# A change to a kernel

A Trainium2 kernel in raw Bass. Each change is traced through the code before it is run; then its result is given, and at the end why.

## The inputs

From the reference program:

~~~python
D_MODEL = 1024
BATCH = 1
SEQ = 256
DEPTH = 1
ATTN_HEADS = 8
ATTN_HEAD_DIM = 64
ATTN_WIDTH = ATTN_HEADS * ATTN_HEAD_DIM
MOBA_BLOCK = 256
MOBA_TOP_K = 3
Q_BLOCK = 128
MLSTM_HEADS = 4
MLSTM_HEAD_DIM = 128
MLSTM_WIDTH = MLSTM_HEADS * MLSTM_HEAD_DIM
MLSTM_CHUNK = 128
CONV_WIDTH = 4
FFN_HIDDEN = -(-8 * D_MODEL // (3 * 256)) * 256
NORM_EPS = 1e-6
IN_SPLITS = (ATTN_WIDTH, ATTN_WIDTH, ATTN_WIDTH,
             MLSTM_WIDTH, MLSTM_WIDTH, MLSTM_WIDTH, MLSTM_WIDTH,
             MLSTM_HEADS, MLSTM_HEADS, D_MODEL, D_MODEL)
IN_WIDTH = sum(IN_SPLITS)
kernel_name = 'hybrid_moba_mlstm_swiglu'
_drawn_inputs = setup_inputs
def setup_inputs(seed: int = 0) -> dict:
    key = jax.random.key(seed)
    ks = jax.random.split(key, 16)
    f32 = jnp.float32
    nrm = lambda k, shp: jax.random.normal(k, shp, f32)
    return {
        'x': nrm(ks[0], (BATCH, SEQ, D_MODEL)),
        'mix_norm_g': 1.0 + 0.02 * nrm(ks[1], (DEPTH, D_MODEL)),
        'w_in': nrm(ks[2], (DEPTH, D_MODEL, IN_WIDTH)) * D_MODEL ** -0.5,
        'conv_qk': nrm(ks[3], (DEPTH, CONV_WIDTH, 2 * MLSTM_WIDTH)) * CONV_WIDTH ** -0.5,
        'b_igate': 0.1 * nrm(ks[4], (DEPTH, MLSTM_HEADS)),
        'b_fgate': jnp.linspace(3.0, 6.0, MLSTM_HEADS, dtype=f32)[None, :] + 0.1 * nrm(ks[5], (DEPTH, MLSTM_HEADS)),
        'mlstm_norm_g': 1.0 + 0.02 * nrm(ks[6], (DEPTH, MLSTM_WIDTH)),
        'w_out_attn': nrm(ks[7], (DEPTH, ATTN_WIDTH, D_MODEL)) * ATTN_WIDTH ** -0.5,
        'w_out_mlstm': nrm(ks[8], (DEPTH, MLSTM_WIDTH, D_MODEL)) * MLSTM_WIDTH ** -0.5,
        'w_o': nrm(ks[9], (DEPTH, D_MODEL, D_MODEL)) * D_MODEL ** -0.5,
        'ffn_norm_g': 1.0 + 0.02 * nrm(ks[10], (DEPTH, D_MODEL)),
        'w_ffn_gate': nrm(ks[11], (DEPTH, D_MODEL, FFN_HIDDEN)) * D_MODEL ** -0.5,
        'w_ffn_up': nrm(ks[12], (DEPTH, D_MODEL, FFN_HIDDEN)) * D_MODEL ** -0.5,
        'w_ffn_down': nrm(ks[13], (DEPTH, FFN_HIDDEN, D_MODEL)) * FFN_HIDDEN ** -0.5,
        'final_norm_g': 1.0 + 0.02 * nrm(ks[14], (D_MODEL,)),
    }
def setup_inputs(seed=0):
    import zlib
    import numpy as np
    out = dict(_drawn_inputs(seed))
    spreads = {}
    factors = {'mix_norm_g': 2.738,
     'b_igate': 64.0,
     'mlstm_norm_g': 5.43,
     'ffn_norm_g': 4.402,
     'final_norm_g': 8.265}
    for name, (base, spread) in spreads.items():
        noise = np.random.default_rng([zlib.crc32(name.encode()), seed]).standard_normal(out[name].shape)
        drawn = base * np.exp(spread * noise) if base else spread * noise
        out[name] = jnp.asarray(drawn.astype(out[name].dtype))
    for name, factor in factors.items():
        out[name] = (out[name] * factor).astype(out[name].dtype)
    return out
~~~

## The kernel

This version passes the check below. Parts that the changes do not touch are left out, as marked.

~~~python
from contextlib import ExitStack
import concourse.bass as bass
from concourse import mybir
ALU = mybir.AluOpType
ACT = mybir.ActivationFunctionType
F32 = mybir.dt.float32
F32R = mybir.dt.float32r
BF16 = mybir.dt.bfloat16
P = 128
S = 256
T = S // P
D = 1024
KT = D // P
H_A, D_A = 8, 64
H_M, D_M = 4, 128
W_A, W_M = H_A * D_A, H_M * D_M
CONV = 4
F = 2816
EPS = 1e-6
MASKED = -1e30
LOWEST = -3.0e38
Q_A, K_A, V_A = 0, W_A, 2 * W_A
Q_M = 3 * W_A
K_M, V_M, O_M = Q_M + W_M, Q_M + 2 * W_M, Q_M + 3 * W_M
I_M = Q_M + 4 * W_M
G_A = I_M + 2 * H_M
G_M = G_A + D
CH = 2048
RAW = 3
RING = 6
BLOCKS = [Q_M, K_M, Q_A, K_A, V_A, V_M, O_M, G_A, G_A + 512, G_M, G_M + 512]
FEATURE_MAJOR = 4
GATES = 7
NB = len(BLOCKS)
C_OUT = 2 * NB
C_WO = C_OUT + 4
C_FFN = C_WO + 4
FG = F // 256
FIRST = 0
HALVES = (slice(0, D // 2), slice(D // 2, D))
WARM = 32
AHEAD = 4
def slot_of(c):
    return c % RING
def build(nc, x, mix_norm_g, w_in, conv_qk, b_igate, b_fgate, mlstm_norm_g, w_out_attn,
          w_out_mlstm, w_o, ffn_norm_g, w_ffn_gate, w_ffn_up, w_ffn_down, final_norm_g, out):
    x_d = x[0].rearrange("(t p) n -> p t n", p=P)
    out_d = out[0].rearrange("(t p) n -> p t n", p=P)
    w_in_k = w_in[0].rearrange("(k p) n -> p k n", p=P)
    wo_k = w_o[0].rearrange("(k p) n -> p k n", p=P)
    woa_k = w_out_attn[0].rearrange("(k p) n -> p k n", p=P)
    wom_k = w_out_mlstm[0].rearrange("(k p) n -> p k n", p=P)
    gate_k = w_ffn_gate[0].rearrange("(k p) n -> p k n", p=P)
    up_k = w_ffn_up[0].rearrange("(k p) n -> p k n", p=P)
    down_k = w_ffn_down[0].rearrange("(k p) n -> p k n", p=P)
    with ExitStack() as ctx:
        def sb(name, shape, dt=F32):
            return ctx.enter_context(nc.sbuf_tensor(name, shape, dt))
        def sem(name):
            return ctx.enter_context(nc.semaphore(name))
        w_raw = sb("w_raw", [P, RAW, CH])
        w_hi = sb("w_hi", [P, RING, CH], F32R)
        w_lo = sb("w_lo", [P, RING, CH], F32R)
        hT_hi = sb("hT_hi", [P, KT, S], F32R)
        hT_lo = sb("hT_lo", [P, KT, S], F32R)
        yT_hi = sb("yT_hi", [P, 8, S], F32R)
        yT_lo = sb("yT_lo", [P, 8, S], F32R)
# ... lines 68 to 76 left out
        ident = sb("ident", [P, P])
# ... lines 78 to 97 left out
        rb_t = region_b[:, :].rearrange("p (t n) -> p t n", t=T)
        qk_m = region_a[:, :].rearrange("p (f n) -> p f n", f=8)
        qk_a = region_b[:, :].rearrange("p (f n) -> p f n", f=8)
        hid = region_a[:, 0:1024].rearrange("p (s n) -> p s n", s=2)
# ... lines 102 to 119 left out
        pp = ctx.enter_context(nc.psum_tensor("pp", [P, 4, 512], F32))
        pa = ctx.enter_context(nc.psum_tensor("pa", [P, 4, 512], F32))
# ... lines 122 to 129 left out
        chunk_loaded = [sem(f"chunk_loaded{s}") for s in range(RAW)]
        hi_ready = sem("hi_ready")
        lo_ready = sem("lo_ready")
        chunk_used = sem("chunk_used")
# ... lines 134 to 153 left out
        hT_lo_set = sem("hT_lo_set")
# ... lines 155 to 195 left out
        m_hi_set = sem("m_hi_set")
        m_lo_set = sem("m_lo_set")
        wo_half = sem("wo_half")
        x2_ready = sem("x2_ready")
        silu_f_done = sem("silu_f_done")
        hid_turned = sem("hid_turned")
        prod_done = sem("prod_done")
        a_hi_set = sem("a_hi_set")
        a_lo_set = sem("a_lo_set")
        ffn_out_done = sem("ffn_out_done")
        x3_ready = sem("x3_ready")
        gained = sem("gained")
        out00_ready, out01_ready, out10_ready, out11_ready = (sem(f"out{n}_ready") for n in ("00", "01", "10", "11"))
# ... lines 209 to 211 left out
        def chunk_source(c):
            if c < C_OUT:
                b, h = divmod(c, 2)
                if b < FEATURE_MAJOR or b >= GATES:
                    return w_in_k[:, :, BLOCKS[b] + 256 * h:BLOCKS[b] + 256 * (h + 1)]
                return w_in_k[:, 4 * h:4 * h + 4, BLOCKS[b]:BLOCKS[b] + 512]
            if c < C_WO:
                n, m = divmod(c - C_OUT, 2)
                return (woa_k, wom_k)[m][:, :, 512 * n:512 * (n + 1)]
            if c < C_FFN:
                h, n = divmod(c - C_WO, 2)
                return wo_k[:, 4 * h:4 * h + 4, 512 * n:512 * (n + 1)]
            return (gate_k, up_k)[c - C_FFN][:, :, 0:256]
        def as_source(ap, src):
            return ap.rearrange("p (k n) -> p k n", n=src.shape[-1])
        @block.sync
        def _(sp):
            def load(c, src):
                if c >= RAW:
                    sp.wait_ge(lo_ready, c - RAW + 1)
                if c == RAW:
                    sp.wait_ge(first_half_lo, 1)
                if c == 0:
                    sp.dma_start(as_source(w_raw[:, 0, 0:CH // 2], src), src[:, 0:4]).then_inc(first_half_loaded, 16)
                    sp.dma_start(as_source(w_raw[:, 0, CH // 2:CH], src), src[:, 4:8]).then_inc(chunk_loaded[0], 16)
                else:
                    sp.dma_start(as_source(w_raw[:, c % RAW, :], src), src).then_inc(chunk_loaded[c % RAW], 16)
            sp.dma_start(x_t[:, 0], x_d[:, 0]).then_inc(x_loaded[0], 16)
            sp.dma_start(x_t[:, 1], x_d[:, 1]).then_inc(x_loaded[1], 16)
            sp.dma_start(gain_mix, mix_norm_g[0:1, :].to_broadcast([P, D])).then_inc(gmix_loaded, 16)
            for c in range(C_FFN + 2):
                load(c, chunk_source(c))
                if c == 0:
                    sp.dma_start(vec_rows[0:4, :], mlstm_norm_g.rearrange("a (h p) -> (a h) p", p=P)).then_inc(vec_loaded, 16)
                    sp.dma_start(vec_rows[4:36, :], conv_qk.rearrange("a j (f p) -> (a j f) p", p=P)).then_inc(vec_loaded, 16)
                    with nc.allow_non_contiguous_dma(reason="four biases"):
                        sp.dma_start(b_if[:, 0:1], b_igate.rearrange("a h -> h a")).then_inc(bif_loaded, 16)
                        sp.dma_start(b_if[:, 1:2], b_fgate.rearrange("a h -> h a")).then_inc(bif_loaded, 16)
                if c == 1:
                    with nc.allow_non_contiguous_dma(reason="eight gate columns"):
                        sp.dma_start(wif_raw, w_in_k[:, :, I_M:I_M + 2 * H_M]).then_inc(wif_loaded, 16)
                if c == 25:
                    sp.wait_ge(prob_turned, H_A // 2)
                    sp.dma_start(x_sb[:, :].rearrange("p (t n) -> p t n", t=T), x_d).then_inc(x_reloaded, 16)
                    sp.wait_ge(pv_done, H_A // 2)
                    sp.dma_start(gain_ffn, ffn_norm_g[0:1, :].to_broadcast([P, D])).then_inc(gain_ffn_loaded, 16)
                    sp.wait_ge(num_done, H_M)
                    sp.dma_start(gain_fin, final_norm_g.rearrange("(a n) -> a n", a=1).to_broadcast([P, D])
                                 ).then_inc(gain_fin_loaded, 16)
            with sp.Fori(0, (FG - 1) // 2) as i:
                for j in range(2):
                    c = C_FFN + 2 + 3 * j
                    srcs = (gate_k[:, :, bass.ds(i * 512 + 256 * (1 + j), 256)],
                            up_k[:, :, bass.ds(i * 512 + 256 * (1 + j), 256)],
                            down_k[:, bass.ds(i * 4 + 2 * j, 2), :])
                    for r, src in enumerate(srcs):
                        slot = (c + r) % RAW
                        sp.wait_ge(lo_ready, i * 6 + (c + r - RAW + 1))
                        n = 1024 if r == 2 else 256
                        sp.dma_start(w_raw[:, slot, :].rearrange("p (k n) -> p k n", n=n), src
                                     ).then_inc(chunk_loaded[slot], 16)
            c = C_FFN + 2 + 3 * (FG - 1)
            load(c, down_k[:, 2 * (FG - 1):2 * FG, :])
            for ready, t, h in ((out00_ready, 0, 0), (out01_ready, 0, 1), (out10_ready, 1, 0)):
                sp.wait_ge(ready, 1)
                sp.dma_start(out_d[:, t, HALVES[h]], rb_t[:, t, HALVES[h]]).then_inc(stored, 16)
            sp.wait_ge(stored, 16 * 4)
        @block.gpsimd
        def _(pool):
            steps = [0]
            def link(ins):
                steps[0] += 1
                ins.then_inc(pool_step, 1)
                pool.wait_ge(pool_step, steps[0])
            def rsqrt(n):
                pool.wait_ge(sumsq_done, 2 * n + 1)
                link(nc.gpsimd.tensor_scalar(meansq[:, n:n + 1], sumsq[:, 2 * n:2 * n + 1], EPS, None, ALU.add))
                pool.wait_ge(sumsq_done, 2 * n + 2)
                link(nc.gpsimd.tensor_tensor(meansq[:, n:n + 1], meansq[:, n:n + 1],
                                             sumsq[:, 2 * n + 1:2 * n + 2], ALU.add))
                nc.gpsimd.tensor_tensor(rstd[:, n:n + 1], meansq[:, n:n + 1], minus_half[:, 0:1],
                                        ALU.pow).then_inc(rstd_done, 1)
            nc.gpsimd.memset(minus_half[:, :], -0.5).then_inc(squares_warm, 1)
            link(nc.gpsimd.memset(ident[:, :], 0.0))
            nc.gpsimd.affine_select(out=ident[:, :], in_=ident[:, :], compare_op=ALU.not_equal, fill=1.0,
                                    base=0, pattern=[[-1, P]], channel_multiplier=1).then_inc(ident_set, 1)
            nc.gpsimd.memset(wif_pad, 0.0).then_inc(wif_zeroed, 1)
            for t in range(T):
                rsqrt(t)
            pool.wait_ge(first_half_hi, 1)
            nc.gpsimd.tensor_tensor(w_lo[:, 0, 0:CH // 2], w_raw[:, 0, 0:CH // 2],
                                    w_hi[:, 0, 0:CH // 2].bitcast(F32), ALU.subtract).then_inc(first_half_lo, 1)
            nc.gpsimd.memset(row_one, 1.0).then_inc(ones_set, 1)
            link(nc.gpsimd.memset(sel, 0.0))
            link(nc.gpsimd.affine_select(out=sel.rearrange("p (h n) -> p h n", h=H_M),
                                    in_=sel.rearrange("p (h n) -> p h n", h=H_M),
                                    compare_op=ALU.not_equal, fill=-1.0, base=0,
                                    pattern=[[-1, H_M], [0, P]], channel_multiplier=1))
            nc.gpsimd.affine_select(out=sel.rearrange("p (h n) -> p h n", h=H_M),
                                    in_=sel.rearrange("p (h n) -> p h n", h=H_M),
                                    compare_op=ALU.not_equal, fill=-1.0, base=-32,
                                    pattern=[[-1, H_M], [0, P]], channel_multiplier=1).then_inc(sel_set, 1)
            link(nc.gpsimd.iota(dist[:, 0:128], pattern=[[1, 128]], base=0, channel_multiplier=-1,
                                allow_small_or_imprecise_dtypes=True))
            link(nc.gpsimd.iota(dist[:, 128:384], pattern=[[1, 256]], base=-128, channel_multiplier=-1,
                                allow_small_or_imprecise_dtypes=True))
            for h in range(H_A):
                slope = 2.0 ** (-8.0 * (h + 1) / H_A)
                ins = nc.gpsimd.tensor_scalar(alibi[:, h, :], dist, slope * D_A ** 0.5, None, ALU.mult)
            link(ins)
            for lo in (0, 256):
                part = alibi[:, :, lo:lo + 128]
                nc.gpsimd.affine_select(out=part, in_=part, compare_op=ALU.is_ge, fill=MASKED, base=0,
                                        pattern=[[0, H_A], [-1, 128]], channel_multiplier=1
                                        ).then_inc(alibi_set, 1)
            pool.wait_ge(w_exp_done, 2 * H_M)
            for lo in (0, 256):
                part = wm[:, :, lo:lo + 128]
                nc.gpsimd.affine_select(out=part, in_=part, compare_op=ALU.is_ge, fill=0.0, base=0,
                                        pattern=[[0, H_M], [1, 128]], channel_multiplier=-1
                                        ).then_inc(w_masked, 1)
            pool.wait_ge(var_set, H_M)
            link(nc.gpsimd.tensor_scalar(lnv[:, :], mv[:, :, 1], EPS, None, ALU.add))
            nc.gpsimd.tensor_tensor(lnr[:, :], lnv[:, :], minus_half[:, :], ALU.pow).then_inc(lnr_set, 1)
            for n in range(2, 6):
                rsqrt(n)
        @block.scalar
        def _(act):
            def split_hi(c):
                act.wait_ge(chunk_loaded[c % RAW], 16 * (c // RAW + 1))
                if c >= RING:
                    act.wait_ge(chunk_used, c - RING + 1)
                nc.scalar.activation(w_hi[:, slot_of(c), :], w_raw[:, c % RAW, :], ACT.Copy).then_inc(hi_ready, 1)
            def square(n, h, wait, value):
                act.wait_ge(wait, value)
                if n:
                    act.wait_ge(sumsq_done, 2 * n + h - 1)
                half = slice(512 * h, 512 * (h + 1))
                nc.scalar.activation(o_sb[:, half], x_t[:, n % 2, half], ACT.Square, scale=D ** -0.5,
                                     accum_out=sumsq[:, 2 * n + h:2 * n + h + 1]).then_inc(sumsq_done, 1)
            def turn_hi(e, t, banks, which=(0, 1)):
                for b in which:
                    act.wait_ge(turned, 2 * e + b + 1)
                    nc.scalar.activation(hT_hi[:, 4 * b:4 * b + 4, t * P:(t + 1) * P],
                                         banks[b].rearrange("p (k n) -> p k n", k=4), ACT.Copy).then_inc(hT_hi_set, 1)
            def tap3(c):
                b, h = divmod(c, 2)
                act.wait_ge(chunk_used, c + 1)
                if c == 0:
                    act.wait_ge(vcol_set, 1)
                for f in range(2):
                    ft = 4 * b + 2 * h + f
                    col = 4 + 3 * 8 + ft
                    ins = nc.scalar.activation(qk_m[:, ft, :], pp[:, 2 * (b % 2) + h, f * S:(f + 1) * S],
                                               ACT.Copy, scale=vcol[:, col:col + 1])
                ins.then_inc(tap3_done, 1)
            def copy_qk(c):
                b, h = divmod(c, 2)
                act.wait_ge(chunk_used, c + 1)
                ft = 4 * (b - 2) + 2 * h
                nc.scalar.activation(qk_a[:, ft:ft + 2, :],
                                     pp[:, 2 * (b % 2) + h, :].rearrange("p (f n) -> p f n", f=2),
                                     ACT.Copy).then_inc(proj_free[b % 2], 1)
            def read_gate(c):
                b, h = divmod(c, 2)
                act.wait_ge(chunk_used, c + 1)
                n = 2 * ((b - GATES) % 2) + h
                nc.scalar.activation((region_a, region_b)[(b - GATES) // 2][:, 512 * n:512 * (n + 1)],
                                     pp[:, 2 * (b % 2) + h, :], ACT.Sigmoid).then_inc(proj_free[b % 2], 1)
            def merged_hi(j):
                act.wait_ge(merged, j + 1)
                nc.scalar.activation(hT_hi[:, 2 * j:2 * j + 2, :], qk_m[:, 2 * j:2 * j + 2, :], ACT.Copy
                                     ).then_inc(m_hi_set, 1)
            def read_block(b, dst, func):
                for t in range(T):
                    if t == 0:
                        act.wait_ge(tile0_done, b - FEATURE_MAJOR + 1)
                    else:
                        act.wait_ge(chunk_used, 2 * b + 2)
                    nc.scalar.activation(dst(t), pp[:, 2 * (b % 2) + t, :], func).then_inc(proj_free[b % 2], 1)
            def softmax_exp(p):
                act.wait_ge(nsmax_set, p + 1)
                for e in range(2):
                    for lo, hi, q in ((0, 128, 0), (128, 384, 1)):
                        n = 4 * p + 2 * e + q
                        part = prob[:, p % 2, e, lo:hi]
                        ins = nc.scalar.activation(part, part, ACT.Exp, bias=nsmax[:, n:n + 1],
                                                   scale=D_A ** -0.5, accum_out=ssum[:, n:n + 1])
                ins.then_inc(exp_done, 1)
            def copy_pT(p):
                act.wait_ge(prob_turned, p + 1)
                if p:
                    act.wait_ge(pv_done, p)
                else:
                    act.wait_ge(m_spread, 1)
                for e in range(2):
                    ins = nc.scalar.activation(pT[:, e, :], pa[:, 2 + e, 0:384], ACT.Copy)
                ins.then_inc(pT_set, 1)
            def ya_hi(p):
                act.wait_ge(pv_done, p + 1)
                nc.scalar.activation(yT_hi[:, p, :], pa[:, 0, 0:S], ACT.Copy).then_inc(ya_hi_set, 1)
# ... lines 413 to 511 left out
            square(3, 0, x2_ready, 3)
            split_hi(C_FFN + 3)
            square(3, 1, x2_ready, 4)
            turn_hi(3, 1, (pp[:, 0, :], pp[:, 1, :]))
            split_hi(C_FFN + 4)
            split_hi(C_FFN + 5)
            act.wait_ge(chunk_used, C_FFN + 1)
            nc.scalar.activation(hid[:, 0, :], pa[:, 2, :], ACT.Silu).then_inc(silu_f_done, 1)
            split_hi(C_FFN + 6)
            act.wait_ge(hid_turned, 1)
            nc.scalar.activation(yT_hi[:, 0:2, :], pa[:, 2, :].rearrange("p (f n) -> p f n", f=2), ACT.Copy
                                 ).then_inc(a_hi_set, 1)
            split_hi(C_FFN + 7)
            def hidden(i, g):
                act.wait_ge(chunk_used, i * 6 + (C_FFN + 3 * g))
                if i is not FIRST:
                    act.wait_ge(a_lo_set, i * 2 + (g - 1))
                nc.scalar.activation(hid[:, g % 2, :], pa[:, g % 2, :], ACT.Silu).then_inc(silu_f_done, 1)
                act.wait_ge(prod_done, i * 2 + g + 1)
                if i is not FIRST:
                    act.wait_ge(chunk_used, i * 6 + (C_FFN + 3 * g - 1))
                nc.scalar.activation(yT_hi[:, 2 * (g % 2):2 * (g % 2) + 2, :],
                                     hid[:, g % 2, :].rearrange("p (f n) -> p f n", f=2), ACT.Copy
                                     ).then_inc(a_hi_set, 1)
            hidden(FIRST, 1)
            with act.Fori(1, (FG - 1) // 2) as i:
                for j in range(2):
                    c = C_FFN + 2 + 3 * j
                    for r in range(3):
                        act.wait_ge(chunk_loaded[(c + r) % RAW], i * 32 + 16 * ((c + r) // RAW + 1))
                        act.wait_ge(chunk_used, i * 6 + (c + r - RING + 1))
                        nc.scalar.activation(w_hi[:, slot_of(c + r), :], w_raw[:, (c + r) % RAW, :], ACT.Copy
                                             ).then_inc(hi_ready, 1)
                    hidden(i, j)
            split_hi(C_FFN + 2 + 3 * (FG - 1))
            hidden((FG - 1) // 2, 0)
# ... lines 548 to 559 left out
            act.wait_ge(out11_ready, 1)
            act.dma_start(out_d[:, 1, HALVES[1]], rb_t[:, 1, HALVES[1]]).then_inc(stored, 16)
        @block.vector
        def _(dve):
            steps = [0]
            def link(ins):
                steps[0] += 1
                ins.then_inc(dve_step, 1)
                dve.wait_ge(dve_step, steps[0])
            def split_lo(c):
                dve.wait_ge(hi_ready, c + 1)
                nc.vector.tensor_tensor(w_lo[:, slot_of(c), :], w_raw[:, c % RAW, :],
                                        w_hi[:, slot_of(c), :].bitcast(F32), ALU.subtract).then_inc(lo_ready, 1)
            def turn_lo(e, t, banks):
                for b, bank in enumerate(banks):
                    dve.wait_ge(hT_hi_set, 2 * e + b + 1)
                    part = (slice(None), slice(4 * b, 4 * b + 4), slice(t * P, (t + 1) * P))
                    nc.vector.tensor_tensor(hT_lo[part], bank.rearrange("p (k n) -> p k n", k=4),
                                            hT_hi[part].bitcast(F32), ALU.subtract).then_inc(hT_lo_set, 1)
            def conv(c):
                b, h = divmod(c, 2)
# ... lines 581 to 592 left out
            def score_w(h):
                dve.wait_ge(qk_m_done, h + 1)
                if h == 0:
                    dve.wait_ge(w_masked, 2)
                nc.vector.scalar_tensor_tensor(out=wm[:, h, :], in0=pa[:, h % 2, 0:384], scalar=D_M ** -0.5,
                                               in1=wm[:, h, :], op0=ALU.mult, op1=ALU.mult).then_inc(w_ready, 1)
            def score_max(p):
                dve.wait_ge(alibi_set, 2)
# ... lines 601 to 614 left out
            def prob_scale(p):
                dve.wait_ge(exp_done, p + 1)
                link(nc.vector.reciprocal(sinv[:, 4 * p:4 * p + 4], ssum[:, 4 * p:4 * p + 4]))
                for e in range(2):
                    for lo, hi, q in ((0, 128, 0), (128, 384, 1)):
                        n = 4 * p + 2 * e + q
                        part = prob[:, p % 2, e, lo:hi]
                        ins = nc.vector.tensor_scalar(part, part, sinv[:, n:n + 1], None, ALU.mult)
                ins.then_inc(prob_ready, 1)
            def ya_lo(p):
                dve.wait_ge(ya_hi_set, p + 1)
                nc.vector.tensor_tensor(yT_lo[:, p, :], pa[:, 0, 0:S], yT_hi[:, p, :].bitcast(F32),
                                        ALU.subtract).then_inc(ya_lo_set, 1)
# ... lines 628 to 651 left out
            def merge_attention(n):
                if n == 0:
                    dve.wait_ge(proj_free[0], 10)
                    dve.wait_ge(proj_free[1], 8)
                dve.wait_ge(chunk_used, C_OUT + 2 * n + 1)
                part = region_a[:, 1024 * n:1024 * (n + 1)]
                nc.vector.tensor_tensor(part, (pa, pp)[n][:, 0:2, :].rearrange("p b n -> p (b n)"), part, ALU.mult)
            def merge_mlstm(n):
                dve.wait_ge(chunk_used, C_OUT + 2 * n + 2)
                for b in range(2):
                    part = slice(512 * (2 * n + b), 512 * (2 * n + b + 1))
                    link(nc.vector.tensor_tensor(region_b[:, part], (pa, pp)[n][:, 2 + b, :], region_b[:, part],
                                                 ALU.mult))
                    nc.vector.tensor_tensor(region_a[:, part], region_a[:, part], region_b[:, part], ALU.add
                                            ).then_inc(merged, 1)
            def merged_lo(j):
                dve.wait_ge(m_hi_set, j + 1)
                nc.vector.tensor_tensor(hT_lo[:, 2 * j:2 * j + 2, :], qk_m[:, 2 * j:2 * j + 2, :],
                                        hT_hi[:, 2 * j:2 * j + 2, :].bitcast(F32), ALU.subtract
                                        ).then_inc(m_lo_set, 1)
            def residual(t, n, bank, done, value, ready):
                half = slice(512 * n, 512 * (n + 1))
                dve.wait_ge(done, value)
                nc.vector.tensor_tensor(x_t[:, t, half], bank, x_t[:, t, half], ALU.add).then_inc(ready, 1)
            def norm(n, gain):
                t = n % 2
                dve.wait_ge(rstd_done, n + 1)
                for h in range(2):
                    half = slice(512 * h, 512 * (h + 1))
                    nc.vector.scalar_tensor_tensor(out=rb_t[:, t, half], in0=x_t[:, t, half],
                                                   scalar=rstd[:, n:n + 1], in1=gain[:, half],
                                                   op0=ALU.mult, op1=ALU.mult).then_inc(normed, 1)
# ... lines 684 to 813 left out
            residual(1, 1, pp[:, 3, :], chunk_used, C_WO + 4, x2_ready)
            norm(3, gain_ffn)
            turn_lo(3, 1, (pp[:, 0, :], pp[:, 1, :]))
            split_lo(C_FFN + 3)
            split_lo(C_FFN + 4)
            split_lo(C_FFN + 5)
            dve.wait_ge(silu_f_done, 1)
            dve.wait_ge(chunk_used, C_FFN + 2)
            nc.vector.tensor_tensor(hid[:, 0, :], pa[:, 0, :], hid[:, 0, :], ALU.mult).then_inc(prod_done, 1)
            split_lo(C_FFN + 6)
            dve.wait_ge(a_hi_set, 1)
            nc.vector.tensor_tensor(yT_lo[:, 0:2, :], pa[:, 2, :].rearrange("p (f n) -> p f n", f=2),
                                    yT_hi[:, 0:2, :].bitcast(F32), ALU.subtract).then_inc(a_lo_set, 1)
            split_lo(C_FFN + 7)
            def hidden(i, g):
                dve.wait_ge(silu_f_done, i * 2 + g + 1)
                dve.wait_ge(chunk_used, i * 6 + (C_FFN + 3 * g + 1))
                nc.vector.tensor_tensor(hid[:, g % 2, :], pa[:, 2 + g % 2, :], hid[:, g % 2, :], ALU.mult
                                        ).then_inc(prod_done, 1)
                dve.wait_ge(a_hi_set, i * 2 + g + 1)
                part = (slice(None), slice(2 * (g % 2), 2 * (g % 2) + 2), slice(None))
                nc.vector.tensor_tensor(yT_lo[part], hid[:, g % 2, :].rearrange("p (f n) -> p f n", f=2),
                                        yT_hi[part].bitcast(F32), ALU.subtract).then_inc(a_lo_set, 1)
            hidden(FIRST, 1)
            with dve.Fori(1, (FG - 1) // 2) as i:
                for j in range(2):
                    c = C_FFN + 2 + 3 * j
                    for r in range(3):
                        dve.wait_ge(hi_ready, i * 6 + (c + r + 1))
                        nc.vector.tensor_tensor(w_lo[:, slot_of(c + r), :], w_raw[:, (c + r) % RAW, :],
                                                w_hi[:, slot_of(c + r), :].bitcast(F32), ALU.subtract
                                                ).then_inc(lo_ready, 1)
                    hidden(i, j)
            split_lo(C_FFN + 2 + 3 * (FG - 1))
            hidden((FG - 1) // 2, 0)
            dve.wait_ge(gain_fin_loaded, 16)
            for n in range(2):
                residual(0, n, pp[:, n, :], ffn_out_done, n + 1, x3_ready)
            def out_gain(t, half):
                nc.vector.tensor_tensor(rb_t[:, t, half], x_t[:, t, half], gain_fin[:, half], ALU.mult
                                        ).then_inc(gained, 1)
            def out_norm(t, half, ready):
                dve.wait_ge(rstd_done, 5 + t)
                nc.vector.scalar_tensor_tensor(out=rb_t[:, t, half], in0=x_t[:, t, half],
                                               scalar=rstd[:, 4 + t:5 + t], in1=gain_fin[:, half],
                                               op0=ALU.mult, op1=ALU.mult).then_inc(ready, 1)
            dve.wait_ge(x3_ready, 1)
            out_gain(0, HALVES[0])
# ... lines 862 to 868 left out
        def _(pe):
            mm = nc.tensor.matmul
            def feature_chunk(c, bank):
                s = slot_of(c)
                hi, lo = w_hi[:, s, :], w_lo[:, s, :]
                for f in range(2):
                    o = bank[:, f * S:(f + 1) * S]
                    for k in range(KT):
                        w = slice(k * 256 + f * P, k * 256 + (f + 1) * P)
                        mm(o, hi[:, w], hT_hi[:, k, :], start=(k == 0), stop=False)
                        mm(o, hi[:, w], hT_lo[:, k, :], start=False, stop=False)
                        ins = mm(o, lo[:, w], hT_hi[:, k, :], start=False, stop=(k == KT - 1))
                return ins
            def token_product(o, aT_hi, aT_lo, k, t, w, s, start, stop):
                tok = slice(t * P, (t + 1) * P)
                mm(o, aT_hi[:, k, tok], w_hi[:, s, w], start=start, stop=False)
                mm(o, aT_lo[:, k, tok], w_hi[:, s, w], start=False, stop=False)
                return mm(o, aT_hi[:, k, tok], w_lo[:, s, w], start=False, stop=stop)
            def turn(src, banks, halves=None):
                for b, bank in enumerate(banks):
                    if halves is not None:
                        pe.wait_ge(normed, halves + b + 1)
                    for k in range(4):
                        n = 4 * b + k
                        ins = nc.tensor.transpose(bank[:, k * P:(k + 1) * P], src[:, n * P:(n + 1) * P], ident[:, :])
                    ins.then_inc(turned, 1)
# ... lines 895 to 901 left out
            def gates():
                pe.wait_ge(wif_hi_set, 2)
                pe.wait_ge(wif_lo_set, 1)
                for k in range(KT):
                    mm(pa[0:100, 0, 0:S], wif[:, k, :], hT_hi[:, k, :], start=(k == 0), stop=False)
                    ins = mm(pa[0:100, 0, 0:S], wif[:, k, :], hT_lo[:, k, :], start=False, stop=(k == KT - 1))
                ins.then_inc(gates_done, 1)
# ... lines 909 to 922 left out
            def mlstm_scores(h):
                if h == 0:
                    pe.wait_ge(silu_done, 4)
                    pe.wait_ge(rcol_set, 1)
                if h >= 2:
                    pe.wait_ge(w_ready, h - 1)
                q, k = qk_m[:, h, :], qk_m[:, H_M + h, :]
                mm(pa[:, h % 2, 0:S], k[:, 0:P], q, start=True, stop=True)
                mm(pa[:, h % 2, S:384], k[:, P:S], q[:, P:S], start=True, stop=True).then_inc(qk_m_done, 1)
# ... lines 932 to 945 left out
            def prob_turn(p):
                pe.wait_ge(prob_ready, p + 1)
                pe.wait_ge(scores_read, min(2 * p + 4, H_A))
                if p == 3:
                    pe.wait_ge(pT_set, 3)
                for e in range(2):
                    for n in range(3):
                        ins = nc.tensor.transpose(pa[:, 2 + e, n * P:(n + 1) * P],
                                                  prob[:, p % 2, e, n * P:(n + 1) * P], ident[:, :])
                ins.then_inc(prob_turned, 1)
# ... lines 956 to 968 left out
            def numerators(h):
                if h == 0:
                    pe.wait_ge(w_ready, H_M)
                    pe.wait_ge(v_ml_set, 1)
                    pe.wait_ge(proj_free[1], 4)
                else:
                    pe.wait_ge(num_read, h)
                n = D_M + 1
                mm(pa[:, 1, 0:n], wm[:, h, 0:P], vm[:, 0, h, :], start=True, stop=True)
                mm(pa[:, 1, n:2 * n], wm[:, h, P:S], vm[:, 0, h, :], start=True, stop=False)
                mm(pa[:, 1, n:2 * n], wm[:, h, S:384], vm[:, 1, h, :], start=False, stop=True).then_inc(num_done, 1)
            def ym_turn():
                pe.wait_ge(y_normed, 1)
                pe.wait_ge(pT_set, 4)
                for b in range(2):
                    for f in range(2):
                        for t in range(T):
                            h = 2 * b + f
                            ins = nc.tensor.transpose(pa[:, 2 + b, f * S + t * P:f * S + (t + 1) * P],
                                                      o_t[:, t, h * D_M:(h + 1) * D_M], ident[:, :])
                    ins.then_inc(ym_turned, 1)
# ... lines 990 to 1058 left out
            for n in range(2):
                banks = (pa, pp)[n]
                for m in range(2):
# ... lines 1062 to 1071 left out
                    s = slot_of(c)
                    pe.wait_ge(lo_ready, c + 1)
                    for f in range(4):
                        o = banks[:, 2 * m + f // 2, (f % 2) * S:(f % 2 + 1) * S]
                        for k in range(4):
# ... lines 1077 to 1079 left out
                            ins = mm(o, w_lo[:, s, w], yT_hi[:, 4 * m + k, :], start=False, stop=(k == 3))
                    ins.then_inc(chunk_used, 1)
            for t in range(T):
                for h in range(2):
# ... lines 1084 to 1087 left out
                    for n in range(2):
                        c = C_WO + 2 * h + n
                        pe.wait_ge(lo_ready, c + 1)
                        for k in range(4):
                            ins = token_product((pa, pp)[t][:, 2 + n, :], hT_hi, hT_lo, 4 * h + k, t,
                                                slice(512 * k, 512 * (k + 1)), slot_of(c),
                                                h == 0 and k == 0, h == 1 and k == 3)
                        if t == 1:
                            ins.then_inc(chunk_used, 1)
                        elif h == 1:
                            ins.then_inc(wo_half, 1)
            for t in range(T):
                pe.wait_ge(hT_lo_set, 6 + 2 * t)
                for r in range(2):
                    pe.wait_ge(lo_ready, C_FFN + r + 1)
                    for k in range(KT):
                        ins = token_product(pa[:, 2 - 2 * r, t * 256:(t + 1) * 256], hT_hi, hT_lo, k, t,
                                            slice(256 * k, 256 * (k + 1)), slot_of(C_FFN + r),
                                            k == 0, k == KT - 1)
                        if t == 0 and r == 1 and k == 1:
                            turn(rb_t[:, 1], (pp[:, 0, :], pp[:, 1, :]), 6)
                    if t == 1:
                        ins.then_inc(chunk_used, 1)
            def down(a, s, t, k, start, stop):
                for n in range(2):
                    ins = token_product(pp[:, 2 * t + n, :], yT_hi, yT_lo, 2 * a + k, t,
                                        slice(1024 * k + 512 * n, 1024 * k + 512 * (n + 1)), s, start, stop)
                return ins
            def group(i, g):
                start = i is FIRST and g == 1
                c = C_FFN + 3 * g - 1
                for r in range(2):
                    pe.wait_ge(lo_ready, i * 6 + (c + r + 1))
                    if not start:
                        pe.wait_ge((silu_f_done, prod_done)[r], i * 2 + (g - 1))
                    feature_chunk(c + r, pa[:, 2 * r + g % 2, :]).then_inc(chunk_used, 1)
                    if start and r == 0:
                        pe.wait_ge(prod_done, 1)
                        for f in range(2):
                            for t in range(T):
                                ins = nc.tensor.transpose(
                                    pa[:, 2, f * S + t * P:f * S + (t + 1) * P],
                                    hid[:, 0, t * 256 + f * P:t * 256 + (f + 1) * P], ident[:, :])
                        ins.then_inc(hid_turned, 1)
                pe.wait_ge(lo_ready, i * 6 + (c + 3))
                pe.wait_ge(a_lo_set, i * 2 + g)
                for t in range(T):
                    for k in range(2):
                        ins = down((g - 1) % 2, slot_of(c + 2), t, k, start and k == 0, False)
                ins.then_inc(chunk_used, 1)
            group(FIRST, 1)
            group(FIRST, 2)
            with pe.Fori(1, (FG - 1) // 2) as i:
                group(i, 1)
                group(i, 2)
            c = C_FFN + 2 + 3 * (FG - 1)
            pe.wait_ge(lo_ready, c + 1)
            pe.wait_ge(a_lo_set, FG)
            for t in range(T):
                for n in range(2):
# ... lines 1148 to 1152 left out
_INS = ['x', 'mix_norm_g', 'w_in', 'conv_qk', 'b_igate', 'b_fgate', 'mlstm_norm_g', 'w_out_attn',
        'w_out_mlstm', 'w_o', 'ffn_norm_g', 'w_ffn_gate', 'w_ffn_up', 'w_ffn_down', 'final_norm_g']
def kernel(**inputs):
# ... lines 1156 to 1160 left out
    for name in _INS:
        a = np.ascontiguousarray(inputs[name])
        arrays[f"in_{name}"] = a
        args.append(nc.dram_tensor(f"in_{name}", a.shape, mybir.dt.from_np(a.dtype), kind="ExternalInput").ap())
    args.append(nc.dram_tensor("out_x", (1, S, D), F32, kind="ExternalOutput").ap())
# ... lines 1166 to 1168 left out
~~~

## The check

Each version is built for the chip and then run in the instruction-level simulator with its race detector on. The run must end, and the outputs must be finite and agree with the reference within bounds. A version can fail by a data race, a semaphore race, a deadlock, NaN or inf, wrong values, a read of memory that it has not written, or a refusal by the build. The simulator fills memory that was never written with NaN and refuses most reads of bytes that still belong to an earlier tile.

## Change 1, to the kernel above

~~~diff
--- before.py
+++ after.py
@@ -36,12 +36,17 @@
 C_WO = C_OUT + 4
 C_FFN = C_WO + 4
 FG = F // 256
+LAST = C_FFN + 2 + 3 * (FG - 1)
 FIRST = 0
 HALVES = (slice(0, D // 2), slice(D // 2, D))
 WARM = 32
 AHEAD = 4
 def slot_of(c):
     return c % RING
+def pieces(c):
+    return 2 if c in (C_FFN, C_FFN + 1) or (C_FFN + 1 < c < LAST and (c - C_FFN) % 3 != 1) else 1
+def loaded(c):
+    return 16 * sum(pieces(n) for n in range(c % RAW, c + 1, RAW))
 def build(nc, x, mix_norm_g, w_in, conv_qk, b_igate, b_fgate, mlstm_norm_g, w_out_attn,
           w_out_mlstm, w_o, ffn_norm_g, w_ffn_gate, w_ffn_up, w_ffn_down, final_norm_g, out):
     x_d = x[0].rearrange("(t p) n -> p t n", p=P)
@@ -199,6 +204,7 @@
         x2_ready = sem("x2_ready")
         silu_f_done = sem("silu_f_done")
         hid_turned = sem("hid_turned")
+        first_tokens_done = sem("first_tokens_done")
         prod_done = sem("prod_done")
         a_hi_set = sem("a_hi_set")
         a_lo_set = sem("a_lo_set")
@@ -221,7 +227,7 @@
             if c < C_FFN:
                 h, n = divmod(c - C_WO, 2)
                 return wo_k[:, 4 * h:4 * h + 4, 512 * n:512 * (n + 1)]
-            return (gate_k, up_k)[c - C_FFN][:, :, 0:256]
+            raise ValueError(c)
         def as_source(ap, src):
             return ap.rearrange("p (k n) -> p k n", n=src.shape[-1])
         @block.sync
@@ -239,7 +245,15 @@
             sp.dma_start(x_t[:, 0], x_d[:, 0]).then_inc(x_loaded[0], 16)
             sp.dma_start(x_t[:, 1], x_d[:, 1]).then_inc(x_loaded[1], 16)
             sp.dma_start(gain_mix, mix_norm_g[0:1, :].to_broadcast([P, D])).then_inc(gmix_loaded, 16)
+            def load_pair(slot, half, cols):
+                dst = w_raw[:, slot, :].rearrange("p (k e n) -> p k e n", k=4, e=2)
+                for e, src in enumerate((gate_k, up_k)):
+                    sp.dma_start(dst[:, :, e, :], src[:, 4 * half:4 * half + 4, cols]).then_inc(chunk_loaded[slot], 16)
             for c in range(C_FFN + 2):
+                if c >= C_FFN:
+                    sp.wait_ge(lo_ready, c - RAW + 1)
+                    load_pair(c % RAW, c - C_FFN, slice(0, 256))
+                    continue
                 load(c, chunk_source(c))
                 if c == 0:
                     sp.dma_start(vec_rows[0:4, :], mlstm_norm_g.rearrange("a (h p) -> (a h) p", p=P)).then_inc(vec_loaded, 16)
@@ -261,15 +275,14 @@
             with sp.Fori(0, (FG - 1) // 2) as i:
                 for j in range(2):
                     c = C_FFN + 2 + 3 * j
-                    srcs = (gate_k[:, :, bass.ds(i * 512 + 256 * (1 + j), 256)],
-                            up_k[:, :, bass.ds(i * 512 + 256 * (1 + j), 256)],
-                            down_k[:, bass.ds(i * 4 + 2 * j, 2), :])
-                    for r, src in enumerate(srcs):
+                    for r in range(3):
                         slot = (c + r) % RAW
                         sp.wait_ge(lo_ready, i * 6 + (c + r - RAW + 1))
-                        n = 1024 if r == 2 else 256
-                        sp.dma_start(w_raw[:, slot, :].rearrange("p (k n) -> p k n", n=n), src
-                                     ).then_inc(chunk_loaded[slot], 16)
+                        if r < 2:
+                            load_pair(slot, r, bass.ds(i * 512 + 256 * (1 + j), 256))
+                        else:
+                            sp.dma_start(w_raw[:, slot, :].rearrange("p (k n) -> p k n", n=1024),
+                                         down_k[:, bass.ds(i * 4 + 2 * j, 2), :]).then_inc(chunk_loaded[slot], 16)
             c = C_FFN + 2 + 3 * (FG - 1)
             load(c, down_k[:, 2 * (FG - 1):2 * FG, :])
             for ready, t, h in ((out00_ready, 0, 0), (out01_ready, 0, 1), (out10_ready, 1, 0)):
@@ -338,7 +351,7 @@
         @block.scalar
         def _(act):
             def split_hi(c):
-                act.wait_ge(chunk_loaded[c % RAW], 16 * (c // RAW + 1))
+                act.wait_ge(chunk_loaded[c % RAW], loaded(c))
                 if c >= RING:
                     act.wait_ge(chunk_used, c - RING + 1)
                 nc.scalar.activation(w_hi[:, slot_of(c), :], w_raw[:, c % RAW, :], ACT.Copy).then_inc(hi_ready, 1)
@@ -515,30 +528,31 @@
             turn_hi(3, 1, (pp[:, 0, :], pp[:, 1, :]))
             split_hi(C_FFN + 4)
             split_hi(C_FFN + 5)
-            act.wait_ge(chunk_used, C_FFN + 1)
-            nc.scalar.activation(hid[:, 0, :], pa[:, 2, :], ACT.Silu).then_inc(silu_f_done, 1)
-            split_hi(C_FFN + 6)
-            act.wait_ge(hid_turned, 1)
-            nc.scalar.activation(yT_hi[:, 0:2, :], pa[:, 2, :].rearrange("p (f n) -> p f n", f=2), ACT.Copy
-                                 ).then_inc(a_hi_set, 1)
-            split_hi(C_FFN + 7)
             def hidden(i, g):
-                act.wait_ge(chunk_used, i * 6 + (C_FFN + 3 * g))
-                if i is not FIRST:
-                    act.wait_ge(a_lo_set, i * 2 + (g - 1))
-                nc.scalar.activation(hid[:, g % 2, :], pa[:, g % 2, :], ACT.Silu).then_inc(silu_f_done, 1)
-                act.wait_ge(prod_done, i * 2 + g + 1)
-                if i is not FIRST:
+                for t in range(T):
+                    if t == 0:
+                        act.wait_ge(first_tokens_done, i * 2 + (g + 1))
+                    else:
+                        act.wait_ge(chunk_used, i * 6 + (C_FFN + (2 if i is FIRST and g == 0 else 3 * g + 1)))
+                    if not (i is FIRST and g < 2):
+                        act.wait_ge(hid_turned, i * 2 + (g - 1))
+                    nc.scalar.activation(hid[:, g % 2, t * 256:(t + 1) * 256], pa[:, t, 0:256], ACT.Silu
+                                         ).then_inc(silu_f_done, 1)
+                act.wait_ge(hid_turned, i * 2 + (g + 1))
+                if not (i is FIRST and g < 2):
                     act.wait_ge(chunk_used, i * 6 + (C_FFN + 3 * g - 1))
                 nc.scalar.activation(yT_hi[:, 2 * (g % 2):2 * (g % 2) + 2, :],
-                                     hid[:, g % 2, :].rearrange("p (f n) -> p f n", f=2), ACT.Copy
+                                     pa[:, 2 + g % 2, :].rearrange("p (f n) -> p f n", f=2), ACT.Copy
                                      ).then_inc(a_hi_set, 1)
+            hidden(FIRST, 0)
+            split_hi(C_FFN + 6)
+            split_hi(C_FFN + 7)
             hidden(FIRST, 1)
             with act.Fori(1, (FG - 1) // 2) as i:
                 for j in range(2):
                     c = C_FFN + 2 + 3 * j
                     for r in range(3):
-                        act.wait_ge(chunk_loaded[(c + r) % RAW], i * 32 + 16 * ((c + r) // RAW + 1))
+                        act.wait_ge(chunk_loaded[(c + r) % RAW], i * (64, 64, 32)[r] + loaded(c + r))
                         act.wait_ge(chunk_used, i * 6 + (c + r - RING + 1))
                         nc.scalar.activation(w_hi[:, slot_of(c + r), :], w_raw[:, (c + r) % RAW, :], ACT.Copy
                                              ).then_inc(hi_ready, 1)
@@ -817,23 +831,18 @@
             split_lo(C_FFN + 3)
             split_lo(C_FFN + 4)
             split_lo(C_FFN + 5)
-            dve.wait_ge(silu_f_done, 1)
-            dve.wait_ge(chunk_used, C_FFN + 2)
-            nc.vector.tensor_tensor(hid[:, 0, :], pa[:, 0, :], hid[:, 0, :], ALU.mult).then_inc(prod_done, 1)
+            def hidden(i, g):
+                for t in range(T):
+                    dve.wait_ge(silu_f_done, i * 4 + (2 * g + t + 1))
+                    part = hid[:, g % 2, t * 256:(t + 1) * 256]
+                    nc.vector.tensor_tensor(part, pa[:, t, 256:512], part, ALU.mult).then_inc(prod_done, 1)
+                dve.wait_ge(a_hi_set, i * 2 + (g + 1))
+                part = (slice(None), slice(2 * (g % 2), 2 * (g % 2) + 2), slice(None))
+                nc.vector.tensor_tensor(yT_lo[part], pa[:, 2 + g % 2, :].rearrange("p (f n) -> p f n", f=2),
+                                        yT_hi[part].bitcast(F32), ALU.subtract).then_inc(a_lo_set, 1)
+            hidden(FIRST, 0)
             split_lo(C_FFN + 6)
-            dve.wait_ge(a_hi_set, 1)
-            nc.vector.tensor_tensor(yT_lo[:, 0:2, :], pa[:, 2, :].rearrange("p (f n) -> p f n", f=2),
-                                    yT_hi[:, 0:2, :].bitcast(F32), ALU.subtract).then_inc(a_lo_set, 1)
             split_lo(C_FFN + 7)
-            def hidden(i, g):
-                dve.wait_ge(silu_f_done, i * 2 + g + 1)
-                dve.wait_ge(chunk_used, i * 6 + (C_FFN + 3 * g + 1))
-                nc.vector.tensor_tensor(hid[:, g % 2, :], pa[:, 2 + g % 2, :], hid[:, g % 2, :], ALU.mult
-                                        ).then_inc(prod_done, 1)
-                dve.wait_ge(a_hi_set, i * 2 + g + 1)
-                part = (slice(None), slice(2 * (g % 2), 2 * (g % 2) + 2), slice(None))
-                nc.vector.tensor_tensor(yT_lo[part], hid[:, g % 2, :].rearrange("p (f n) -> p f n", f=2),
-                                        yT_hi[part].bitcast(F32), ALU.subtract).then_inc(a_lo_set, 1)
             hidden(FIRST, 1)
             with dve.Fori(1, (FG - 1) // 2) as i:
                 for j in range(2):
@@ -1096,45 +1105,55 @@
                             ins.then_inc(chunk_used, 1)
                         elif h == 1:
                             ins.then_inc(wo_half, 1)
-            for t in range(T):
-                pe.wait_ge(hT_lo_set, 6 + 2 * t)
-                for r in range(2):
-                    pe.wait_ge(lo_ready, C_FFN + r + 1)
-                    for k in range(KT):
-                        ins = token_product(pa[:, 2 - 2 * r, t * 256:(t + 1) * 256], hT_hi, hT_lo, k, t,
-                                            slice(256 * k, 256 * (k + 1)), slot_of(C_FFN + r),
-                                            k == 0, k == KT - 1)
-                        if t == 0 and r == 1 and k == 1:
-                            turn(rb_t[:, 1], (pp[:, 0, :], pp[:, 1, :]), 6)
-                    if t == 1:
-                        ins.then_inc(chunk_used, 1)
             def down(a, s, t, k, start, stop):
                 for n in range(2):
                     ins = token_product(pp[:, 2 * t + n, :], yT_hi, yT_lo, 2 * a + k, t,
                                         slice(1024 * k + 512 * n, 1024 * k + 512 * (n + 1)), s, start, stop)
                 return ins
+            def gate_up(i, g):
+                c = C_FFN + (0 if i is FIRST and g == 0 else 3 * g - 1)
+                for t in range(T):
+                    if i is FIRST and g == 0:
+                        pe.wait_ge(hT_lo_set, 6 + 2 * t)
+                    elif not (i is FIRST and g == 1):
+                        pe.wait_ge(prod_done, i * 4 + (2 * g - 1 + t))
+                    else:
+                        pe.wait_ge(prod_done, 1 + t)
+                    for r in range(2):
+                        pe.wait_ge(lo_ready, i * 6 + (c + r + 1))
+                        for k in range(4 * r, 4 * r + 4):
+                            ins = token_product(pa[:, t, :], hT_hi, hT_lo, k, t, slice(512 * (k % 4), 512 * (k % 4 + 1)),
+                                                slot_of(c + r), k == 0, k == KT - 1)
+                            if i is FIRST and g == 0 and t == 0 and k == 4:
+                                turn(rb_t[:, 1], (pp[:, 0, :], pp[:, 1, :]), 6)
+                        if t == 1:
+                            ins.then_inc(chunk_used, 1)
+                    if t == 0:
+                        ins.then_inc(first_tokens_done, 1)
+            def turn_hidden(i, g):
+                pe.wait_ge(prod_done, i * 4 + (2 * g + 2))
+                if not (i is FIRST and g < 2):
+                    pe.wait_ge(a_lo_set, i * 2 + (g - 1))
+                for f in range(2):
+                    for t in range(T):
+                        ins = nc.tensor.transpose(
+                            pa[:, 2 + g % 2, f * S + t * P:f * S + (t + 1) * P],
+                            hid[:, g % 2, t * 256 + f * P:t * 256 + (f + 1) * P], ident[:, :])
+                ins.then_inc(hid_turned, 1)
             def group(i, g):
                 start = i is FIRST and g == 1
                 c = C_FFN + 3 * g - 1
-                for r in range(2):
-                    pe.wait_ge(lo_ready, i * 6 + (c + r + 1))
-                    if not start:
-                        pe.wait_ge((silu_f_done, prod_done)[r], i * 2 + (g - 1))
-                    feature_chunk(c + r, pa[:, 2 * r + g % 2, :]).then_inc(chunk_used, 1)
-                    if start and r == 0:
-                        pe.wait_ge(prod_done, 1)
-                        for f in range(2):
-                            for t in range(T):
-                                ins = nc.tensor.transpose(
-                                    pa[:, 2, f * S + t * P:f * S + (t + 1) * P],
-                                    hid[:, 0, t * 256 + f * P:t * 256 + (f + 1) * P], ident[:, :])
-                        ins.then_inc(hid_turned, 1)
+                gate_up(i, g)
                 pe.wait_ge(lo_ready, i * 6 + (c + 3))
                 pe.wait_ge(a_lo_set, i * 2 + g)
                 for t in range(T):
                     for k in range(2):
                         ins = down((g - 1) % 2, slot_of(c + 2), t, k, start and k == 0, False)
+                    if t == 0:
+                        turn_hidden(i, g)
                 ins.then_inc(chunk_used, 1)
+            gate_up(FIRST, 0)
+            turn_hidden(FIRST, 0)
             group(FIRST, 1)
             group(FIRST, 2)
             with pe.Fori(1, (FG - 1) // 2) as i:
~~~

### Trace

1. The diff, in order.
   - Constants: LAST, `pieces(c)`, `loaded(c)`.
   - A new semaphore `first_tokens_done`; `chunk_source` raises past C_FFN.
   - SP: `load_pair` fills a `w_raw` slot with two DMAs (four k tiles of gate and up interleaved), for c = 30, 31 and in the loop.
   - ACT: `split_hi` waits on `loaded(c)`; `hidden` works per token tile on pa banks 0 and 1, and takes yT_hi from pa banks 2 and 3; loop load waits change.
   - DVE: `hidden` multiplies per tile and subtracts from pa banks 2 and 3.
   - PE: `gate_up` and `turn_hidden` replace the feature-major gate and up, and every group's hidden is transposed.

2. Constants: NB=11, so C_OUT=22, C_WO=26, C_FFN=30, FG=11, LAST=62. `pieces` gives 2 for 30, 31, 32, 33, then 1 for 34 (34-30=4, remainder 1), 2 for 35 and 36, 1 for 37, and 1 for 62. Loader: c=32+3j, r=0,1 paired, r=2 single. These agree.

3. Do the load counts match the increments? Slot 2 holds 2,5,…,29 (ten), then 32 with two: `loaded(32)`=192. Slot 0 at 33: ten, plus 30 and 33 twice each: 224. Slot 1 at 34: ten, 31 twice, 34 once: 208. One loop trip adds 35 and 38 to slot 2, four DMAs = 64; slot 0 also 64; slot 1 32. That is `(64, 64, 32)[r]`, and for j=1 the slots repeat because 3 mod RAW is 0. LAST: 10+20+1=31, 496. Every wait is the full total of its semaphore so far. The next pair for a slot is issued only after `lo_ready` reaches c-RAW+1, thus after the earlier wait was met. Partial completions of the two DMAs cannot satisfy it, which heeds the Trainium skill's DMA page warning on shared semaphores.

4. Does the layout match? `"p (k e n)"` with k=4, e=2 gives n=256; the source is [P,4,256]. Chunk r holds k=4r..4r+3, each 256 gate then 256 up columns. PE uses `slice(512 * (k % 4), ...)` with `slot_of(c + r)` and k in 4r..4r+3. Thus pa[:,t,0:256] is gate and 256:512 is up, with tokens on partitions. One output is 512 fp32, exactly one bank. Only one accumulation group is open in each pa bank, started at k==0 and closed at k==7.

5. Number groups G=2i+g. Chunk counts: gate_up(0) leaves chunk_used=32, group 1 makes 34 after gate/up and 35 after down; group 2 makes 37 and 38. ACT's wait at t=1 is 30+2 for G=0 and 30+3G+1 otherwise: 34, 37, and 61 for G=10. PE reaches 61 after chunks 59 and 60. At t=0 the wait is `first_tokens_done` ≥ G+1, incremented by the k=7 matmul; the inner `turn` has its own `ins`. MATMULs complete in program order by the skill's TensorE page, so this last one covers the tile.

6. Can pa bank t be overwritten before both halves are read? DVE waits `silu_f_done` ≥ 2G+t+1, so its up read follows ACT's gate read of that bank. PE's next write waits `prod_done` ≥ 2G-1+t (in G-1 terms, 2(G-1)+1+t); for G=1 it is 1+t, the same formula. The bank is never touched by two engines at once; while DVE reads bank 0, ACT may read bank 1.

7. Are pa banks 0 to 3 free at G=0? Banks 0 and 1 held the attention output, whose merge precedes w_o's operands; if the e=2 transposes used them, `hT_lo_set` ≥ 6 covers both ACT and DVE reads. Bank 2 or 3 held w_o token-0 results; the residual reading them feeds norm 2, so the same wait covers them. The e=3 turn writes pp banks 0 and 1, as before, and down starts there only after `a_lo_set` ≥ 1, which DVE issues after `turn_lo(3)`.

8. Hidden slot reuse. ACT writes hid[G%2] only after `hid_turned` ≥ G-1, the transposes of G-2; for G=2 that is 1. The transposes wait `prod_done` ≥ 2G+2, both tiles. They write pa bank 2+G%2 after `a_lo_set` ≥ G-1, the last read of G-2. ACT reads it after `hid_turned` ≥ G+1, DVE after `a_hi_set` ≥ G+1. No bank overlap remains. The layout f*S+t*P gives [feature, f, token], as yT needs. Initial region_a bytes were merged values, already consumed before w_o.

9. yT reuse. ACT waits chunk_used ≥ 30+3G-1: for G=2, 35, the end of group 1, whose down reads a=0. For G=3, 38, the end of group 2. DVE's yT_lo write follows through `a_hi_set`. Down for G-1 waits `a_lo_set` ≥ G. G=0 and 1 skip the wait; earlier readers were w_out matmuls, finished before `first_tokens_done`.

10. Does moving the transposes between down t=0 and t=1 deadlock? G=1: PE needs lo_ready 35 (split_lo(34), issued before hidden(0)) and a_lo_set 1, then prod_done 4. ACT after hidden(0) does split 36 (chunk_used ≥ 31) and 37 (≥ 32), both met by gate_up(0), then hidden(1). DVE has the same order. Middle, G=2: ACT's split 40 needs chunk_used 35, end of group 1, whose last wait is prod_done 4, made before ACT's yT copy of hidden(1). Then gate_up(2) uses 35 and 36, already split, and down uses 37, also split. Last: split 62 needs chunk_used 57, chunk 56 used by gate_up(9), ahead of group 9's end. Then hidden(10) meets group 10, whose chunk 61 was split before hidden(9). No cycle.

11. Does the first gate_up block at the turn? At t=0, k=4 PE waits normed 7 and 8 after lo_ready 32. The old code also waited for lo_ready 32 before its turn, and norm 3 depends on residual 1 at chunk_used 30, pool and ACT squares, none of which needs gate_up(0). The order of the unseen split 30 to 32 is unchanged.

12. Accumulation: pp banks start only at G=1, k==0, once per bank. The transposes between t=0 and t=1 go to pa 2 or 3, so their clears leave pp's bits intact. DVE has one PSUM input in each instruction. Removed waits on hid have replacements in step 8.

13. The tail is partly left out (lines 548 to 559, 862 to 868, 1148 to 1152); final `a_lo_set` ≥ 11 is met by hidden(5,0), and chunk_used counts are unchanged.

14. No fault survives. The riskiest access is PE rewriting pa[:,t] for the next group; `prod_done, i * 4 + (2 * g - 1 + t)` closes it. The forecast is a pass, with residual risk in unseen lines.

Verdict before the run: it passes the check (chance of passing: 88 in 100).

### Result

The version passed the check. It also gave the right result on a Trainium2 chip.

## Why change 1 passed

A near version deadlocked:

~~~text
DeadlockException: Deadlock detected!
simulate(): machine quiescent with 7 timeline(s) still parked — deadlock:
  Core 0: PE waits for DVE, DVE waits for ACT, ACT waits for PE.
  The program has branches, so an instruction said to be still to come may never run.
  Core 0: PE is stuck at I-2918 (EventSemaphore, just before kernel.py:1139): prod_done (Sem185) is 5 and must be >= 6. DVE I-1133 (TensorTensor, kernel.py:838) adds 1 on each pass of its loop, and DVE is stuck in that loop at I-1137; 5 more instructions would add to it.
[cut]
~~~

From that version to this one:

~~~diff
--- before.py
+++ after.py
@@ -534,5 +534,5 @@
                         act.wait_ge(first_tokens_done, i * 2 + (g + 1))
                     else:
-                        act.wait_ge(chunk_used, i * 6 + (C_FFN + max(3 * g + 1, 2)))
+                        act.wait_ge(chunk_used, i * 6 + (C_FFN + (2 if i is FIRST and g == 0 else 3 * g + 1)))
                     if not (i is FIRST and g < 2):
                         act.wait_ge(hid_turned, i * 2 + (g - 1))
@@ -1112,5 +1112,5 @@
                 return ins
             def gate_up(i, g):
-                c = C_FFN + max(3 * g - 1, 0)
+                c = C_FFN + (0 if i is FIRST and g == 0 else 3 * g - 1)
                 for t in range(T):
                     if i is FIRST and g == 0:
~~~

The fragile place is the wait for the second token tile in ACT's `hidden`. PE now runs `turn_hidden` between the two halves of `down`, and only the end of `down` adds the group's third `chunk_used`. Silu of tile 1 must therefore wait for the gate and up chunks alone.

`(2 if i is FIRST and g == 0 else 3 * g + 1)` does that. At i=1, g=0 (group 2) ACT waits for 6+30+1 = 37, which PE reaches after chunks 35 and 36.

The near version wrote `max(3 * g + 1, 2)`. Inside the loop g=0 recurs, so it asked for 38. That value comes after `turn_hidden`, and `turn_hidden` waits for `prod_done` ≥ 2·2+2 = 6. The count stood at 5: four from groups 0 and 1, one from tile 0 of group 2. The message prints exactly "5 and must be >= 6", with DVE waiting for ACT and ACT for PE. ACT's own wait is cut from the message, but the code gives it: `chunk_used` ≥ 38 is the only wait at group 2 whose value differs between the two versions.

The rule is from the code: a wait may not ask for an increment that its own result must release. The changed `c` in `gate_up` has the same value in both versions, since PE reaches g=0 only at FIRST.

The trace in hindsight. Step 5 decided it: it ran ACT's tile-1 wait as 34, 37 and 61 and matched 61 to chunks 59 and 60. Step 10 then placed the transposes inside the group and found no cycle. The closing step named the rewrite of `pa[:,t]` as riskiest, while the near version broke at the `chunk_used` wait; both places are closed in the trace.

Steps 7, 11 and 13 rested partly on left-out lines. The pass settles those for the simulator run, and the chip run gave the right result.

To carry over. When a helper is shared by a peeled first call and a loop, evaluate each wait for the repeated g=0 at i=1. Check that the count it asks for is added before the consumer that its own result feeds.
